# A change to a kernel

A Trainium2 kernel in raw Bass. Each change is traced through the code before it is run; then its result is given, and at the end why.

## The inputs

From the reference program:

~~~python
D_MODEL = 1024
BATCH = 1
SEQ = 512
DEPTH = 2
DEC_BATCH = 8
DEC_SEQ = 8
PAST_LEN = 2048
PAGE_SIZE = 128
HEAD_DIM = 64
MIX_WIDTH = 3 * D_MODEL // 4
MEM_WIDTH = D_MODEL - MIX_WIDTH
MEM_HEADS = MEM_WIDTH // HEAD_DIM
N_MEM = 256
N_HEADS = MIX_WIDTH // HEAD_DIM
KV_HEADS = 4
GROUP = N_HEADS // KV_HEADS
KV_WIDTH = KV_HEADS * HEAD_DIM
CONV_WIDTH = 3
CMP_BLOCK = 32
CMP_STRIDE = 16
SEL_BLOCK = 64
N_SEL = 16
WINDOW = 512
ROT_DIM = HEAD_DIM // 4
ROPE_THETA = 500000.0
NORM_EPS = 1e-6
FORCE_BONUS = 1e4
Q_BLOCK = 64
N_CONV_LAYERS = (DEPTH + 1) // 2
N_NSA_LAYERS = DEPTH // 2
CONV_SPLITS = (MEM_WIDTH, MEM_WIDTH, MIX_WIDTH, MIX_WIDTH, MIX_WIDTH, MIX_WIDTH)
NSA_SPLITS = (MEM_WIDTH, MEM_WIDTH, MIX_WIDTH) + (KV_WIDTH,) * 6 + (3 * N_HEADS, MIX_WIDTH)
CONV_IN = sum(CONV_SPLITS)
NSA_IN = sum(NSA_SPLITS)
kernel_name = 'hybrid_shortconv_nsa_memory_decoder_step'
_drawn_inputs = setup_inputs
def setup_inputs(seed: int = 0) -> dict:
    key = jax.random.key(seed)
    ks = jax.random.split(key, 24)
    f32 = jnp.float32
    n_pages = PAST_LEN // PAGE_SIZE
    n_used = DEC_BATCH * n_pages
    n_pool = n_used + max(1, n_used // 4)
    w_keep = min(WINDOW, PAST_LEN)
    def nrm(k, shape, s=1.0):
        return s * jax.random.normal(k, shape, f32)
    page_table = jax.random.permutation(ks[6], n_pool)[:n_used].reshape(DEC_BATCH, n_pages).astype(jnp.int32)
    return {
        'x_prompt': nrm(ks[0], (BATCH, SEQ, D_MODEL)),
        'x_sample': nrm(ks[1], (DEC_BATCH, DEC_SEQ, D_MODEL)),
        'mem_prompt': nrm(ks[2], (BATCH, N_MEM, D_MODEL)),
        'cache_mem_kv': nrm(ks[3], (DEPTH, DEC_BATCH, N_MEM, 2, MEM_HEADS, HEAD_DIM)),
        'cache_cmp_kv': nrm(ks[4], (N_NSA_LAYERS, n_pool, PAGE_SIZE, 2, KV_HEADS, HEAD_DIM)),
        'cache_sel_kv': nrm(ks[5], (N_NSA_LAYERS, n_pool, PAGE_SIZE, 2, KV_HEADS, HEAD_DIM)),
        'page_table': page_table,
        'state_conv': nrm(ks[7], (N_CONV_LAYERS, DEC_BATCH, CONV_WIDTH - 1, MIX_WIDTH)),
        'state_win_kv': nrm(ks[8], (N_NSA_LAYERS, DEC_BATCH, w_keep, 2, KV_HEADS, HEAD_DIM)),
        'norm_g': 1.0 + nrm(ks[9], (DEPTH, D_MODEL), 0.1),
        'final_norm_g': 1.0 + nrm(ks[10], (D_MODEL,), 0.1),
        'mem_norm_g': 1.0 + nrm(ks[11], (DEPTH, D_MODEL), 0.1),
        'w_mem_kv': nrm(ks[12], (DEPTH, D_MODEL, 2 * MEM_WIDTH), D_MODEL ** -0.5),
        'w_in_conv': nrm(ks[13], (N_CONV_LAYERS, D_MODEL, CONV_IN), D_MODEL ** -0.5),
        'conv_w': nrm(ks[14], (N_CONV_LAYERS, CONV_WIDTH, MIX_WIDTH), CONV_WIDTH ** -0.5),
        'w_in_nsa': nrm(ks[15], (N_NSA_LAYERS, D_MODEL, NSA_IN), D_MODEL ** -0.5),
        'cmp_pos_w': (CMP_BLOCK ** -0.5) * (1.0 + nrm(ks[16], (N_NSA_LAYERS, 2, CMP_BLOCK, HEAD_DIM), 0.2)),
        'cmp_phi': nrm(ks[17], (N_NSA_LAYERS, 2, HEAD_DIM, HEAD_DIM), HEAD_DIM ** -0.5),
        'w_out': nrm(ks[18], (DEPTH, D_MODEL, D_MODEL), D_MODEL ** -0.5),
    }
def setup_inputs(seed=0):
    import zlib
    import numpy as np
    out = dict(_drawn_inputs(seed))
    spreads = {}
    factors = {'cache_sel_kv': 4.319}
    for name, (base, spread) in spreads.items():
        noise = np.random.default_rng([zlib.crc32(name.encode()), seed]).standard_normal(out[name].shape)
        drawn = base * np.exp(spread * noise) if base else spread * noise
        out[name] = jnp.asarray(drawn.astype(out[name].dtype))
    for name, factor in factors.items():
        out[name] = (out[name] * factor).astype(out[name].dtype)
    return out
~~~

## The kernel

This version passes the check below. Parts that the changes do not touch are left out, as marked.

~~~python
from contextlib import ExitStack
import numpy as np
import concourse.bass as bass
from concourse import mybir
F32 = mybir.dt.float32
I32 = mybir.dt.int32
ALU = mybir.AluOpType
ACT = mybir.ActivationFunctionType
AX = mybir.AxisListType.X
D = 1024
KD = D // 128
SEQ = 512
NB, NT = 8, 8
NS = NB * NT
PT = SEQ // 128
# ... lines 16 to 69 left out
for _n, _w in [("ident", 128), ("causal", 128), ("cmp_add", 128), ("cmp_mul", 128), ("same_gt", 128),
# ... lines 71 to 96 left out
    else:
        NSA_WORK += [(_n, "full", t, (t,)) for t in range(TT)]
C0_BLOCKS = 4
SILUS = 8
MEM_TURNS = [("k", 0), ("k", 1), ("p", 0), ("p", 1), ("k", 2), ("k", 3), ("p", 2), ("p", 3), ("k", 4), ("k", 5),
             ("p", 4), ("p", 5), ("s", 0), ("p", 6), ("p", 7), ("k", 6), ("k", 7), ("s", 1), ("s", 2), ("s", 3)]
def mem_taker(kind, i):
    return "A" if kind == "k" or i % 2 else "D"
# ... lines 105 to 110 stand in the diff
    def value(self, each, plus, base=0):
        rest = base + each * self.n + plus
        if isinstance(self.i, int):
            return self.i * self.per * each + rest
        assert rest > 0
        return self.i * (self.per * each) + rest
    def at(self, stride, plus=0):
        return self.i * (self.per * stride) + (self.n * stride + plus)
class Links:
# ... lines 120 to 126 left out
    def link(self, ins):
        self.did(ins)
        self.settle()
# ... lines 130 to 134 left out
def build(nc, I, O):
    ctx = ExitStack()
    with ctx:
# ... lines 138 to 141 left out
        PS = ctx.enter_context(nc.psum_tensor("PS", [128, 8, 512], F32))
        gates_dram = nc.dram_tensor("gates_scratch", [NS, 36], F32, kind="Internal").ap()
# ... lines 144 to 176 left out
        P1.append(at(20992, 1280).rearrange("p (t c) -> p t c", t=TT))
# ... lines 178 to 194 left out
        QT = at(26112, 3072).rearrange("p (r g c) -> p r g c", r=3, g=2)
# ... lines 196 to 213 left out
        SP = [at(2560 * n, 2560) for n in range(3)]
        PT_ = [at(13312 + 2560 * n, 2560) for n in range(2)]
        FUT = at(7680, 512)
        CSP = at(12288, 512)
        CPT = at(12800, 512)
# ... lines 219 to 300 left out
        pa_s, pa_m, pa_p, pa_n, pa_t, pa_ca, pa_cd, pa_v, pa_mix = [
            sem("pa_" + n) for n in ("scored", "max", "probs", "normed", "p_turned", "copied_act", "copied_dve",
                                     "values", "mixed")]
        pc_s, pc_m, pc_p, pc_n, pc_t, pc_c = [
            sem("pc_" + n) for n in ("scored", "shifted", "probs", "normed", "p_turned", "copied")]
# ... lines 306 to 341 left out
            return 2 * (x % 2) + gg
        def p_blocks(b):
            if b < 2:
                return [(b, ti, 0, 128 * ti) for ti in range(PT)]
            if b < 4:
                return [(b - 2, ti, 1, 128 * (ti - 1)) for ti in range(1, PT)] + [(b - 2, 3, 3, 384)]
            return [(gg, ti, 2, 256 * gg + 128 * (ti - 2)) for gg in range(2) for ti in (2, 3)]
        def p_column(gg, j):
# ... lines 350 to 356 stand in the diff
        def mem_turn(kind, i):
            return MEM_TURNS.index((kind, i))
        def mem_bank(kind, i):
            return 4 + mem_turn(kind, i) % 2
        def mem_took(l, n):
            who = mem_taker(*MEM_TURNS[n])
            each = [mem_taker(*w) for w in MEM_TURNS]
            return mt_a if who == "A" else mt_d, l * each.count(who) + each[:n + 1].count(who)
# ... lines 365 to 393 left out
        def _(sp):
# ... lines 395 to 502 left out
            sp.wait_ge(pa_t, BANKS_OF_P * (UNITS - 2))
            quad_load(sp, 0, 2, range(2), sa_lo)
            sp.wait_ge(pa_t, BANKS_OF_P * (UNITS - 1))
            quad_load(sp, 0, 3, range(2), sa_lo)
            sp.wait_ge(pa_s, PT * UNITS)
# ... lines 508 to 537 left out
        def _(pool):
# ... lines 539 to 607 left out
            pool.wait_ge(pa_t, BANKS_OF_P * (UNITS - 2))
            quad_load(pool, 0, 2, range(2, 4), sa_hi)
            pool.wait_ge(pa_t, BANKS_OF_P * (UNITS - 1))
# ... lines 611 to 621 left out
        def _(act):
# ... lines 623 to 650 left out
            for l in range(2):
                for m in range(2):
                    act.wait_ge(product, 2 * l + m + 1)
                    nc.scalar.copy(MKV[l][:, m, :], PS[:, 2 * l + m, :]).then_inc(kv_taken, 1)
            for l in range(2):
                act.wait_ge(kt_turned, l + 1)
                nc.scalar.copy(KTm[l].rearrange("p g m -> p (g m)"), PS[:, 4 + l, :]).then_inc(kt_taken, 1)
# ... lines 658 to 668 left out
            def copy_rows(b):
                for r in range(2):
                    act.wait_ge(cp_sum, 2 * b + r + 1)
                    nc.scalar.copy(CR[r], PS[:, 6 + r, :]).then_inc(cp_rows, 1)
# ... lines 673 to 676 left out
            def keep_blocks(b):
                act.wait_ge(cp_phi, b + 1)
                nc.scalar.copy(KC[:, :, b, 0:NC], PS[:, 7, 0:256].rearrange("p (g n) -> p g n", g=2)[:, :, 0:NC])
                nc.scalar.copy(VC[0:NC, b, :], PS[0:NC, 7, 256:512]).then_inc(cp_took, 1)
            for c in range(CT):
# ... lines 682 to 691 left out
                nc.scalar.copy(Cb[:, 384:576], PS[:, 4, 0:192]).then_inc(c_copied, 1)
# ... lines 693 to 707 left out
            def mem_act(l):
# ... lines 709 to 714 left out
                def exps(n):
                    T, pr = l * PT + n, n % 2
                    act.wait_ge(ma_m, 2 * (T + 1))
                    if n >= 2:
                        act.wait_ge(ma_t, 2 * (T - 1))
                    for h in range(4):
                        nc.scalar.activation(Pm[pr][:, h, :], PS[:, 2 * pr + h % 2, 256 * (h // 2):256 * (h // 2) + 256],
                                             ACT.Exp, bias=rs(60 + 8 * pr + h, 61 + 8 * pr + h),
                                             accum_out=rs(76 + 8 * pr + h, 77 + 8 * pr + h)).then_inc(ma_p, 1)
                def keys(b):
# ... lines 725 to 727 left out
                    nc.scalar.copy(KTb[l][b % 4].rearrange("p g m -> p (g m)"), PS[:, mem_bank("k", b), :]).then_inc(mt_a, 1)
                def probs(i):
                    n, g = i // 2, i % 2
                    act.wait_ge(ma_t, 2 * PT * l + i + 1)
                    nc.scalar.copy(PTm[l][g][:, :, 128 * n:128 * n + 128],
# ... lines 733 to 742 left out
                def sample_probs(p):
# ... lines 744 to 746 left out
                    nc.scalar.copy(SPTm[l][p % 2], PS[:, mem_bank("s", p), :]).then_inc(mt_a, 1)
                exps(0)
                keys(0)
                keys(1)
                exps(1)
# ... lines 752 to 754 left out
                exps(2)
                sample_exps(0)
                probs(3)
                exps(3)
# ... lines 759 to 781 left out
            for e, (n, kind, i, banks) in enumerate(NSA_WORK):
                c = CHUNK_ORDER[n]
                act.wait_ge(product, PBASE[B_N] + e + 1)
                if kind == "gate":
# ... lines 786 to 789 left out
                elif kind == "half":
                    if i < PT:
                        ins = nc.scalar.copy(P1[c][:, i, :], PS[:, i, 0:256])
                    else:
                        nc.scalar.copy(P1[c][0:NS, i, 0:128], PS[0:NS, i, 0:128])
                        ins = nc.scalar.copy(P1[c][0:NS, i, 128:256], PS[NS:128, i, 0:128])
                elif i < PT:
                    ins = nc.scalar.copy(P1[c][:, i, :], PS[:, i, :])
                else:
                    nc.scalar.copy(P1[c][0:NS, i, 0:256], PS[0:NS, i, 0:256])
                    ins = nc.scalar.copy(P1[c][0:NS, i, 256:512], PS[NS:128, i, 0:256])
# ... lines 801 to 815 left out
            for j in range(10):
                act.wait_ge(r_turned, j + 1)
                if j < 6:
                    nc.scalar.activation(QT[:, j // 2, j % 2, :], PS[:, j % 4, :], ACT.Copy, scale=-SCALE).then_inc(r_took, 1)
                else:
                    K = (KTs, KTw)[(j - 6) // 2]
                    nc.scalar.copy(K[:, j % 2, :], PS[:, j % 4, :]).then_inc(r_took, 1)
            act.wait_ge(cp_sum, PAGE_TILES // 2 + PT)
            nc.scalar.copy(CRp[0:NCP, :], PS[0:NCP, 2, :]).then_inc(cp_rows, 1)
            act.wait_ge(cp_turned, NB + 1)
            nc.scalar.copy(BLp[:, :, 0:NCP], PS[:, 3, :].rearrange("p (s c) -> p s c", s=4)[:, :, 0:NCP]
# ... lines 827 to 829 left out
            for gg in range(2):
                nc.scalar.copy(KCp[64 * gg:64 * gg + 64, :, 32 * gg:32 * gg + NCP],
                               PS[64 * gg:64 * gg + 64, 5, 0:256].rearrange("p (g n) -> p g n", g=2)[:, :, 0:NCP])
            for h in range(KVH):
                ins = nc.scalar.copy(VCp[32 * h:32 * h + NCP, h // 2, 64 * (h % 2):64 * (h % 2) + 64],
                                     PS[0:NCP, 5, 256 + 64 * h:320 + 64 * h])
            ins.then_inc(cp_took, 1)
            def cmp_exps(r):
                act.wait_ge(pc_m, r + 1)
                nc.scalar.activation(CSP, CSP, ACT.Exp, scale=-1.0).then_inc(pc_p, 1)
            def cmp_copy(r):
# ... lines 841 to 847 stand in the diff
                ti = KEY_TILES[0][i]
                nk, o = 128 * (ti + 1), KEY_TILES[1][ti]
                act.wait_ge(pa_m, 4 * u + i + 1)
                for gg in range(2):
                    S = SP[u % 3][:, 1280 * gg + o:1280 * gg + o + nk]
                    c = 4 * gg + ti
                    ins = nc.scalar.activation(S, S, ACT.Exp, bias=unit_stats(u, "max")[:, c:c + 1], scale=-1.0,
                                               accum_out=unit_stats(u, "sum")[:, c:c + 1])
                ins.then_inc(pa_p, 1)
            def copies(u, b):
                g = BANKS_OF_P * u + b
# ... lines 859 to 872 stand in the diff
                copies(u, 2)
                exps(u + 2, 1)
                exps(u + 2, 2)
                exps(u + 2, 3)
                if u % 4 == 1 and u // 4 < 2:
                    cmp_exps(u // 4 + 1)
                if u % 4 == 3 and u // 4 < 2:
                    cmp_copy(u // 4 + 1)
            def front(t, prev):
                def took(first, last):
                    for j in range(first, last):
                        act.wait_ge(sa_ft, t.value(10, j + 1, base=START.sa_ft))
                        if j < 8:
                            nc.scalar.copy(skv(t.at(1), j // 2)[:, 2 * (j % 2):2 * (j % 2) + 2, 0:256],
                                           PS[:, 6 + j % 2, :].rearrange("p (q c) -> p q c", q=2)).then_inc(sa_fa, 1)
                        else:
                            nc.scalar.copy(SWKT[:, j - 8, :], PS[:, 6 + j % 2, :]).then_inc(sa_fa, 1)
# ... lines 890 to 913 left out
            def back(t, fronts):
                for j in range(0, 6, 2):
                    act.wait_ge(sa_bt, t.value(6, j + 1, base=START.sa_bt))
                    act.wait_ge(sa_used, t.value(6, j - 1, base=START.sa_used))
                    nc.scalar.copy(SPT[0], PS[:, 6, :].rearrange("p (s c) -> p s c", s=4)).then_inc(sa_ba, 1)
# ... lines 919 to 925 left out
        def _(pe):
            def mm(out, lhsT, rhs, start=True, stop=True):
                return nc.tensor.matmul(out, lhsT, rhs, start=start, stop=stop, skip_group_check=True)
            def turn(out, in_):
                return nc.tensor.transpose(out, in_, ident[0:in_.shape[0], 0:in_.shape[0]])
            pe.wait_ge(const_in, 48)
            def norm_turns(first, count):
                for j in range(first, first + count):
                    pe.wait_ge(scaled, j + 1)
                    for half in range(2):
# ... lines 936 to 938 left out
                        for k in range(4):
                            ins = turn(PS[:, n % 4, 128 * k:128 * k + 128],
# ... lines 941 to 944 left out
            for l in range(2):
                pe.wait_ge(w_in[l], 16)
                for m in range(2):
                    for k in range(KD):
                        ins = mm(PS[:, 2 * l + m, :], memT[l][:, k, 128 * m:128 * m + 128], W[l][:, k, :],
                                 k == 0, k == KD - 1)
                    ins.then_inc(product, 1)
            for l in range(2):
                pe.wait_ge(kv_taken, 2 * (l + 1))
                for g in range(2):
                    for m in range(2):
                        ins = turn(PS[:, 4 + l, 256 * g + 128 * m:256 * g + 128 * m + 128],
                                   MKV[l][:, m, 128 * g:128 * g + 128])
                ins.then_inc(kt_turned, 1)
            def chunk(src, Wb, taken, beside=None):
                for t in range(TT):
                    if taken is not None:
                        pe.wait_ge(*taken(t))
                    for k in range(KD):
                        if t < PT:
                            ins = mm(PS[:, t, :], src[:, k, 128 * t:128 * t + 128], Wb[:, k, :], k == 0, k == KD - 1)
                        else:
                            for h in range(2):
                                ins = mm(PS[64 * h:64 * h + 64, t, 0:256], src[:, k, SEQ:SEQ + NS],
# ... lines 969 to 976 left out
            for i in range(C0_BLOCKS):
                for k in range(KD):
                    mm(PS[:, 2 * i, 0:384], W[0][:, k, 128 * i:128 * i + 128], HT[:, k, 0:384], k == 0, k == KD - 1)
                    ins = mm(PS[:, 2 * i + 1, 0:192], W[0][:, k, 128 * i:128 * i + 128], HT[:, k, 384:576], k == 0,
# ... lines 981 to 983 left out
            def sums(A, Bp, p, tiles, per, name, out):
                n, o = per * tiles, per * (tiles - 1 - p)
                mm(out, C(name)[:, o:o + n], A, p == 0, False)
                mm(out, C(name)[:, o + 1:o + 1 + n], Bp, False, p == tiles - 1).then_inc(cp_sum, 1)
            def turn_blocks(rows, bank, nch):
                for s in range(4):
                    ins = turn(PS[:, bank, 128 * s:128 * s + nch], rows[0:nch, 128 * s:128 * s + 128])
                ins.then_inc(cp_turned, 1)
            def phi(BL, bank, nch):
                for g in range(2):
                    mm(PS[:, bank, 128 * g:128 * g + nch], S("phi_k"), BL[:, g, 0:nch])
                for g in range(2):
                    ins = mm(PS[0:nch, bank, 256 + 128 * g:384 + 128 * g], BL[:, 2 + g, 0:nch], S("phi_v"))
                ins.then_inc(cp_phi, 1)
            def page_sums(T):
# ... lines 999 to 1006 left out
                for tp in range(2):
                    for m in range(2):
                        p = 64 * tp + 32 * m
                        ins = mm(PS[p:p + 32, 6 + r, :], C("chunk4")[:, o:o + 32], rows_of(T - 1 + tp)[m])
# ... lines 1011 to 1047 left out
            def mem_pe(l):
# ... lines 1049 to 1052 left out
                def scores(n):
                    T, pr = l * PT + n, n % 2
                    if n >= 2:
                        pe.wait_ge(ma_p, 4 * (T - 1))
                    for h in range(4):
                        o = 64 * (h % 2)
                        ins = mm(PS[:, 2 * pr + h % 2, 256 * (h // 2):256 * (h // 2) + 256],
                                 MQT[l][o:o + 64, h // 2, 128 * n:128 * n + 128], KTm[l][o:o + 64, h // 2, :])
                    ins.then_inc(ma_s, 1)
# ... lines 1062 to 1070 left out
                def values(g):
                    pe.wait_ge(*mem_took(l, mem_turn("p", 6 + g)))
                    if g == 0:
                        pe.wait_ge(ma_p, 4 * PT * (l + 1))
                    for m in range(2):
                        for hh in range(2):
                            h = 256 + 128 * g + 64 * hh
                            ins = mm(PS[64 * hh:64 * hh + 64, g, :], MKV[l][:, m, h:h + 64], PTm[l][g][:, 2 * hh + m, :],
                                     m == 0, m == 1)
                    ins.then_inc(ma_o, 1)
# ... lines 1081 to 1101 left out
                def sample_turns(p):
                    pe.wait_ge(ms_p, NB // 2 * l + p + 1)
                    bank_free("s", p)
                    for i in range(2):
                        for m in range(2):
                            c = 128 * (2 * i + m)
                            ins = turn(PS[:, mem_bank("s", p), c:c + 128], SPs[l][(2 * p + i) % 4][:, 128 * m:128 * m + 128])
                    ins.then_inc(ms_t, 1)
                def sample_values(p):
# ... lines 1111 to 1113 left out
                    for i in range(2):
                        b = 2 * p + i
                        pe.wait_ge(ms_vin[b % 4], 32 * l + 16 * (b // 4 + 1))
                        for m in range(2):
                            for h in range(4):
                                c = 128 * (2 * i + m) + 32 * h
                                ins = mm(PS[32 * h:32 * h + 32, 2, 64 * b:64 * b + 64], SPTm[l][p % 2][:, c:c + 32],
                                         MCv[b % 4][:, m, 64 * h:64 * h + 64], m == 0, m == 1)
                    ins.then_inc(ms_o, 1)
                scores(0)
                scores(1)
# ... lines 1125 to 1128 left out
                scores(2)
# ... lines 1130 to 1134 left out
                scores(3)
# ... lines 1136 to 1146 left out
                values(0)
                values(1)
# ... lines 1149 to 1157 left out
                for b in range(NB):
                    ins = turn(PS[0:HD, 4 + b // 4, 128 * (b % 4):128 * (b % 4) + 128], SOm[l][:, b, :])
# ... lines 1160 to 1180 left out
            for e, (n, kind, i, banks) in enumerate(NSA_WORK):
# ... lines 1182 to 1189 left out
                for k in range(KD):
                    first, last = k == 0, k == KD - 1
                    if kind == "gate":
                        o = 128 * i if CHUNK_ORDER[n] == 0 else 256 + 128 * (i - 2) if i < 4 else 128 * (i - 4)
                        mm(PS[:, banks[0], 0:384], W[w][:, k, o:o + 128], HT[:, k, 0:384], first, last)
                        ins = mm(PS[:, banks[1], 0:192], W[w][:, k, o:o + 128], HT[:, k, 384:576], first, last)
                    else:
                        wide = 512 if kind == "full" else 256
                        if i < PT:
                            ins = mm(PS[:, i, 0:wide], HT[:, k, 128 * i:128 * i + 128], W[w][:, k, 0:wide], first, last)
                        else:
                            for h in range(2):
                                ins = mm(PS[64 * h:64 * h + 64, i, 0:wide // 2], HT[:, k, SEQ:SEQ + NS],
# ... lines 1203 to 1206 left out
            for j in range(TT):
                for k in range(KD):
                    ins = mm(PS[:, 5, 36 * j:36 * j + 36], HT[:, k, 128 * j:128 * j + 128], Wg[:, k, :], k == 0, k == KD - 1)
# ... lines 1210 to 1216 left out
            for j in range(10):
                if j >= 4:
                    pe.wait_ge(r_took, j - 3)
                for t in range(PT):
# ... lines 1221 to 1225 left out
                    ins = turn(PS[:, j % 4, 128 * t:128 * t + 128], src)
                ins.then_inc(r_turned, 1)
            for j in range(6):
                r, g = j // 2, j % 2
                src = P1[1 + r // 2][0:NS, PT, 256 * (r % 2) + 128 * g:256 * (r % 2) + 128 * g + 128]
                ins = turn(PS[:, 6, 64 * j:64 * j + 64], src)
            ins.then_inc(r_turned, 1)
            for j in range(4):
                src = P1[3 + j // 2][0:NS, PT, 256 + 128 * (j % 2):384 + 128 * (j % 2)]
                ins = turn(PS[:, 7, 64 * j:64 * j + 64], src)
            ins.then_inc(r_turned, 1)
            pe.wait_ge(r_took, 10)
            for p in range(PT):
                pe.wait_ge(cp_ra, NB * NTL + p + 1)
                pe.wait_ge(cp_rb, NB * NTL + p + 1)
                sums(PA[p % 2], PB[p % 2], p, PT, 8, "chunk", PS[0:8 * PT, 2, :])
            pe.wait_ge(cp_rows, 2 * NB + 1)
            turn_blocks(CRp, 3, NCP)
# ... lines 1244 to 1261 stand in the diff
                    return
                r, gp, s = unit(u)
                x, ti = 4 * u + i, KEY_TILES[0][i]
                nk = 128 * (ti + 1)
                if x >= 2:
                    pe.wait_ge(pa_m, x - 1)
                for gg in range(2):
                    o = 64 * gg
                    ins = mm(PS[:, score_bank(x, gg), 0:nk], QT[o:o + 64, r, gp, 128 * ti:128 * ti + 128],
                             (KTs, KTw)[s][o:o + 64, gp, 0:nk])
                ins.then_inc(pa_s, 1)
# ... lines 1273 to 1283 stand in the diff
                if s == 0:
                    pe.wait_ge(pc_c, r + 1)
# ... lines 1286 to 1293 stand in the diff
                        ins = mm(PS[64 * gg:64 * gg + 64, 6, 128 * j:512], P1[4 + s][:, j, h:h + 64],
                                 PT_[u % 2][:, c:c + n], False, s == 1 and j == PT - 1)
                ins.then_inc(pa_v, 1)
# ... lines 1297 to 1321 stand in the diff
                pe.wait_ge(sa_ba, t.value(3, -3, base=START.sa_ba))
                pe.wait_ge(sa_bd, t.value(3, -3, base=START.sa_bd))
                for j in range(10):
                    if j >= 2:
                        pe.wait_ge(sa_fa if FRONT[j - 2] == "A" else sa_fd, front_value(t, j - 2))
                    if j < 8:
                        if j % 2 == 0:
                            places = 2 if j else 3
                            pe.wait_ge(sa_lo[j // 2][number % places], 32 * (number // places + 1))
                            pe.wait_ge(sa_hi[j // 2][number % places], 32 * (number // places + 1))
                        for q in range(2):
                            for g in range(2):
                                ins = turn(PS[:, 6 + j % 2, 256 * q + 128 * g:256 * q + 128 * g + 128],
                                           skv(number, j // 2)[:, 2 * (j % 2) + q, 128 * g:128 * g + 128])
                    else:
                        if j == 8:
                            pe.wait_ge(sa_w[number % 3], 16 * (number // 3 + 1))
                        for p in range(4):
                            ins = turn(PS[:, 6 + j % 2, 128 * p:128 * p + 128], SWI[number % 3][:, p, 128 * (j - 8):128 * (j - 7)])
                    ins.then_inc(sa_ft, 1)
                    if j == 1:
                        pe.wait_ge(sa_new, t.value(1, 0))
                        for g in range(2):
                            ins = mm(PS[:, 5, 0:NC], QZ[:, g, number, :],
                                     KC[:, g, bass.ds(t.at(1), 1), 0:NC].rearrange("p a n -> p (a n)"), g == 0, g == 1)
                        ins.then_inc(sa_cs, 1)
                    if j == 7:
                        pe.wait_ge(sa_cn, t.value(1, 1))
                        mm(PS[:, 5, 384:384 + NC], C("same_gt"), SPC[n][:, 0:NC]).then_inc(sa_imp, 1)
            def out_turn(number):
                pe.wait_ge(sa_mix, number)
                turn(PS[0:HD, 1, 0:128], SO).then_inc(sa_y, 1)
            def middle(t):
# ... lines 1355 to 1360 left out
                def four(lower, upper):
                    for gp in range(2):
                        for o, parts in ((0, lower), (1, upper)):
                            g, p = 2 * gp + o, 64 * o
                            for bank, c, w, K in parts:
                                ins = mm(PS[32 * g:32 * g + 32, bank, c:c + w],
                                         QZ[p:p + 64, gp, number, 32 * g:32 * g + 32], K(p, gp))
# ... lines 1368 to 1371 left out
                def part(c):
                    return [(c, 0, 512, lambda p, gp: skv(number, c)[p:p + 64, :, 128 * gp:128 * gp + 128])]
                def new(s):
                    return 5, 128 + 64 * s, 64, lambda p, gp: Kn[p:p + 64, s, gp, :]
                both([(4, 0, 512, lambda p, gp: SWKT[p:p + 64, gp, :])], [new(0), new(1)]).then_inc(sa_part, 1)
# ... lines 1377 to 1381 left out
            def back(t, fronts):
# ... lines 1383 to 1391 left out
                def turns(j):
                    if j < 2:
                        pe.wait_ge(sa_fa, t.value(FRONT.count("A"), FRONT.count("A") * fronts + j - 1))
                    pe.wait_ge(sa_ba if j % 2 == 0 else sa_bd, t.value(3, j // 2, base=START.sa_ba))
                    for q, (p, _, _, _, _) in enumerate(tiles[4 * j:4 * j + 4]):
                        ins = turn(PS[0:p.shape[1], 6 + j % 2, 128 * q:128 * q + 128], p)
                    ins.then_inc(sa_bt, 1)
                pe.wait_ge(sa_p, t.value(3, 2, base=START.sa_p))
                turns(0)
                pe.wait_ge(sa_p, t.value(3, 3, base=START.sa_p))
                for j in range(6):
                    if j < 5:
                        turns(j + 1)
                    pe.wait_ge(sa_ba if j % 2 == 0 else sa_bd, t.value(3, j // 2 + 1, base=START.sa_ba))
                    for q, (p, v, out, first, last) in enumerate(tiles[4 * j:4 * j + 4]):
                        for g in range(KVH):
                            ins = mm(out[32 * g:32 * g + 32], SPT[j % 2][0:p.shape[1], q, 32 * g:32 * g + 32],
# ... lines 1409 to 1419 left out
        def _(dve):
            lk = Links(dve, dve_links)
            tt, tcopy, ts = nc.vector.tensor_tensor, nc.vector.tensor_copy, nc.vector.tensor_scalar
# ... lines 1423 to 1429 left out
            def take_h(j, outs):
                for half in range(2):
                    n = 2 * j + half
                    dve.wait_ge(h_turned, n + 1)
                    for dst, g in outs:
                        ins = tt(dst[:, 4 * half:4 * half + 4, :],
# ... lines 1436 to 1440 left out
            lk.link(nc.vector.memset(at(25856, 256), 0.0))
            for r in range(2):
                for tp in range(2):
                    for m in range(2):
# ... lines 1445 to 1447 left out
                        ins = tcopy(SEL[r][p:p + 32, first + skip:first + 32], ident[p:p + 32, p + skip:p + 32])
# ... lines 1449 to 1455 left out
            def page_tile(T):
# ... lines 1457 to 1461 left out
                tt(tile_view(made[0]), tile_view(PG[T % 2]), tile_pos("tile_pos0"), ALU.mult).then_inc(cp_a, 1)
                tt(tile_view(made[1]), tile_view(PG[T % 2]), tile_pos("tile_pos1"), ALU.mult).then_inc(cp_b, 1)
                dve.wait_ge(cp_a, T + 1)
                tt(made[0][:, 0:1024], made[0][:, 0:1024], made[0][:, 1024:2048], ALU.add).then_inc(cp_half, 1)
                dve.wait_ge(cp_b, T + 1)
                tt(made[1][:, 0:1024], made[1][:, 0:1024], made[1][:, 1024:2048], ALU.add).then_inc(cp_half, 1)
# ... lines 1468 to 1470 left out
                tt(rows[0], made[0][:, 0:512], made[0][:, 512:1024], ALU.add).then_inc(cp_ra, 1)
                dve.wait_ge(cp_half, 2 * T + 2)
                tt(rows[1], made[1][:, 0:512], made[1][:, 512:1024], ALU.add).then_inc(cp_rb, 1)
# ... lines 1474 to 1480 left out
            for c in range(CT):
# ... lines 1482 to 1501 left out
                tcopy(CS[:, 18 * c:18 * c + 2], Up[:, 512:514]).then_inc(state_kept, 1)
# ... lines 1503 to 1516 left out
                tt(Y[:, 384:576], Y[:, 384:576], PS[:, 5, 0:192], ALU.mult).then_inc(b_used, 1)
# ... lines 1518 to 1525 left out
            def mem_dve(l, YT):
# ... lines 1527 to 1531 left out
                lk.link(nc.vector.memset(QZm[l], 0.0))
                tcopy(QZm[l][:, :, :, 0:NT], MQT[l][:, :, SEQ:SEQ + NS].rearrange("p g (b t) -> p g b t", b=NB)
# ... lines 1534 to 1541 left out
                def norm(n):
                    T, pr = l * PT + n, n % 2
                    w = rs(92 + 4 * pr, 96 + 4 * pr)
                    dve.wait_ge(ma_p, 4 * (T + 1))
                    lk.link(nc.vector.reciprocal(w, rs(76 + 8 * pr, 80 + 8 * pr)))
                    for h in range(4):
                        ins = ts(Pm[pr][:, h, :], Pm[pr][:, h, :], w[:, h:h + 1], None, ALU.mult)
                    ins.then_inc(ma_n, 1)
                def probs(i):
                    n, g = i // 2, i % 2
                    dve.wait_ge(ma_t, 2 * PT * l + i + 1)
                    tcopy(PTm[l][g][:, :, 128 * n:128 * n + 128],
# ... lines 1554 to 1558 left out
                def sample_probs(p):
# ... lines 1560 to 1562 left out
                    tcopy(SPTm[l][p % 2], PS[:, mem_bank("s", p), :]).then_inc(mt_d, 1)
                def gated(g):
                    dve.wait_ge(ma_o, 2 * l + g + 1)
                    tt(YT[:, g, 0:SEQ], PS[:, g, :], MGT[l][:, g, 0:SEQ], ALU.mult).then_inc(ma_done, 1)
                maxes(0)
                maxes(1)
                norm(0)
                probs(0)
                maxes(2)
                norm(1)
# ... lines 1573 to 1575 left out
                norm(2)
# ... lines 1577 to 1579 left out
                norm(3)
# ... lines 1581 to 1587 left out
                lk.link(nc.vector.reciprocal(rs(104, 112), rs(104, 112)))
                dve.wait_ge(ms_o, NB // 2 * (l + 1))
                tt(SOm[l], PS[:, 2, :].rearrange("p (b d) -> p b d", b=NB), bc(rs(104, 112), HD), ALU.mult).then_inc(ms_n, 1)
                dve.wait_ge(ms_y, l + 1)
                for h in range(4):
                    o, g = 64 * (h % 2), h // 2
                    ins = tt(YT[o:o + 64, g, SEQ:SEQ + NS].rearrange("p (b t) -> p b t", b=NB),
# ... lines 1595 to 1598 left out
            def add_out(first, l):
                for n in range(2):
                    for t in range(TT):
# ... lines 1602 to 1604 left out
                        if t < PT:
                            xs = X[:, t, 512 * n:512 * n + 512]
                            tt(xs, xs, PS[:, t, :], ALU.add).then_inc(out_added, 1)
                        else:
                            for h in range(2):
                                xs = X[0:NS, t, 512 * n + 256 * h:512 * n + 256 * h + 256]
                                ins = tt(xs, xs, PS[NS * h:NS * h + NS, t, 0:256], ALU.add)
# ... lines 1612 to 1614 left out
            def finish(t):
# ... lines 1616 to 1619 left out
                lk.link(nc.vector.reciprocal(q, q))
# ... lines 1621 to 1640 left out
            for g in range(KVH):
                o, gp = 64 * (g % 2), g // 2
                for r in range(GRP):
                    ins = ts(QZ[o:o + 64, gp, :, 32 * g + 8 * r:32 * g + 8 * r + 8],
                             PS[o:o + 64, 6, 64 * (2 * r + gp):64 * (2 * r + gp) + 64].rearrange("p (b t) -> p b t", b=NB),
# ... lines 1646 to 1648 left out
            tcopy(Kn.rearrange("p s g n -> p (s g n)"), PS[:, 7, 0:256]).then_inc(r_spread, 2)
            for p in range(PT):
                if p >= 2:
                    dve.wait_ge(cp_sum, PAGE_TILES // 2 + p - 1)
                tt(heads(PA[p % 2][:, 0:256]), heads(P1[2][:, p, 256:512]), row_pos("pos0", 0), ALU.mult)
                tt(heads(PA[p % 2][:, 256:512]), heads(P1[3][:, p, 0:256]), row_pos("pos0", 1), ALU.mult
# ... lines 1655 to 1659 left out
            lk.did(nc.vector.memset(FUT[:, 0:384], 0.0))
            lk.link(ts(FUT[:, 384:512], C("causal"), -1.0, None, ALU.mult))
            def each(ap):
                return ap.rearrange("p (t g n) -> p t g n", t=PT, g=KVH)
            def seen(name):
                return C(name).rearrange("p (t n) -> p t n", t=PT).unsqueeze(2).to_broadcast([128, PT, KVH, 32])
            def cmp_shift(r):
                low = rs(300, 316).rearrange("p (t g) -> p t g", t=PT)
# ... lines 1668 to 1674 stand in the diff
                total, w = [rs(o, o + 16).rearrange("p (t g) -> p t g", t=PT) for o in (316, 332)]
                dve.wait_ge(pc_p, r + 1)
                lk.link(tt(each(CSP), each(CSP), seen("cmp_mul"), ALU.mult))
                lk.link(nc.vector.tensor_reduce(total, each(CSP), AX, ALU.add))
                lk.link(ts(w, total, 1e-30, None, ALU.max))
                lk.link(nc.vector.reciprocal(w, w))
                lk.link(tt(w, w, Gate[:, 0:PT, 4 * r:4 * r + 4], ALU.mult))
                tt(each(CSP), each(CSP), bc(w, 32), ALU.mult).then_inc(pc_n, 1)
            def lows(u, i):
                if u >= UNITS:
                    return
                x, ti = 4 * u + i, KEY_TILES[0][i]
                nk, o = 128 * (ti + 1), KEY_TILES[1][ti]
                dve.wait_ge(pa_s, x + 1)
                if u >= 3:
                    dve.wait_ge(pa_t, BANKS_OF_P * (u - 2))
                    dve.wait_ge(pa_n, 2 * (u - 2))
                for gg in range(2):
                    c = 4 * gg + ti
                    ins = causal_add(SP[u % 3][:, 1280 * gg + o:1280 * gg + o + nk], PS[:, score_bank(x, gg), 0:nk],
                                     FUT[:, 512 - nk:512], 1.0, 3e38, ALU.add, ALU.min, unit_stats(u, "max")[:, c:c + 1])
                ins.then_inc(pa_m, 1)
            def norm(u):
                if u >= UNITS:
                    return
                r, gp, s = unit(u)
                w = unit_stats(u, "weight")
                w3 = w.rearrange("p (g t) -> p g t", g=2)
                c = 12 * (s + 1) + 4 * r + 2 * gp
                dve.wait_ge(pa_p, 4 * (u + 1))
                lk.link(ts(w, unit_stats(u, "sum"), 1e-30, None, ALU.max))
                lk.link(nc.vector.reciprocal(w, w))
                lk.link(tt(w3, w3, Gate[:, 0:PT, c:c + 2].rearrange("p t g -> p g t"), ALU.mult))
                for gg in range(2):
                    for ti in range(PT):
                        o = 1280 * gg + KEY_TILES[1][ti]
                        S = SP[u % 3][:, o:o + 128 * (ti + 1)]
                        ins = ts(S, S, w[:, 4 * gg + ti:4 * gg + ti + 1], None, ALU.mult)
                    ins.then_inc(pa_n, 1)
            def copies(u, b):
                g = BANKS_OF_P * u + b
# ... lines 1716 to 1733 stand in the diff
                if u >= 2 and u % 2 == 0:
                    mix(u // 2 - 1)
                copies(u, 3)
# ... lines 1737 to 1744 stand in the diff
            def front(t, prev):
                n = t.n % 2
                def took(j):
                    dve.wait_ge(sa_ft, t.value(10, j + 1, base=START.sa_ft))
                    tcopy(skv(t.at(1), j // 2)[:, 2 * (j % 2):2 * (j % 2) + 2, 0:256], PS[:, 6 + j % 2, :].rearrange("p (q c) -> p q c", q=2)
                          ).then_inc(sa_fd, 1)
                def cmp_max():
                    dve.wait_ge(sa_cs, t.value(1, 1))
# ... lines 1753 to 1759 left out
                lk.link(ts(rs(155, 156), rs(141, 142), 1e-30, None, ALU.max))
                lk.link(nc.vector.reciprocal(rs(155, 156), rs(155, 156)))
# ... lines 1762 to 1765 left out
                lk.link(tcopy(SIMP[:, 1:1 + NC], PS[:, 5, 384:384 + NC]))
                lk.link(tt(SCH, SIMP[:, 1:129], SIMP[:, 0:128], ALU.add))
                lk.link(nc.vector.tensor_reduce(SSC[:, 0:NSB - 1], SCH.rearrange("p (n c) -> p n c", c=4), AX, ALU.add))
                lk.link(tt(SS2[:, 0:NSB], SSC[:, 0:NSB], C("forced")[:, 0:NSB], ALU.add))
                for k in range(2):
                    step_dve()
                    lk.link(nc.vector.max(SM8, SS2[:, 0:NSB]))
                    step_dve()
                    lk.link(nc.vector.match_replace(SS2[:, 0:NSB], SM8, SS2[:, 0:NSB], -1.0))
                ts(SMB[:, 0:NSB], SS2[:, 0:NSB], 0.0, NEG, ALU.is_ge, ALU.mult).then_inc(sa_mask, 1)
            def masks(t, cmp_max):
# ... lines 1777 to 1781 left out
                lk.did(tcopy(SNM, cst[:, bass.ds(t.at(-NT, CONST["new_add"][0] + NT * (NB - 1)), 64)]))
                lk.link(tt(PS[:, 4, 0:8], PS[:, 4, 0:8], C("win_add"), ALU.add))
# ... lines 1784 to 1786 left out
                lk.link(nc.vector.tensor_reduce(rs(147, 148), PS[:, 4, :], AX, ALU.max))
# ... lines 1788 to 1806 left out
            def back(t, fronts):
                def took(j):
# ... lines 1809 to 1811 left out
                    tcopy(SPT[1][:, 0:k, :], PS[:, 7, 0:128 * k].rearrange("p (s c) -> p s c", s=k)).then_inc(sa_bd, 1)
                took(1)
                dve.wait_ge(sa_p, t.value(3, 3, base=START.sa_p))
                lk.link(tt(rs(153, 154), rs(153, 154), rs(154, 155), ALU.add))
                lk.link(ts(rs(156, 158), rs(152, 154), 1e-30, None, ALU.max))
                lk.link(nc.vector.reciprocal(rs(156, 158), rs(156, 158)))
                gr = Grow[:, bass.ds(t.at(1), 1), :].squeeze(1)
                lk.did(tcopy(rs(170, 173), gr))
                lk.link(tt(rs(158, 160), rs(156, 158), gr[:, 1:3], ALU.mult))
# ... lines 1821 to 1823 left out
                lk.link(ts(SO, PS[:, 1, 0:HD], rs(170, 171), None, ALU.mult))
                took(5)
                dve.wait_ge(sa_used, t.value(6, 6, base=START.sa_used))
                lk.link(stt(SO, PS[:, 1, HD:2 * HD], rs(159, 160), SO, ALU.mult, ALU.add))
                stt(SO, PS[:, 0, 0:HD], rs(158, 159), SO, ALU.mult, ALU.add).then_inc(sa_mix, 1)
                dve.wait_ge(sa_y, t.value(1, 1, base=START.sa_y))
                for g in range(KVH):
                    o, gp = 64 * (g % 2), g // 2
                    ins = tcopy(HT[o:o + 64, 2 + gp:7 + gp:2, bass.ds(t.at(NT, SEQ), NT)],
# ... lines 1833 to 1840 left out
            lk.link(nc.vector.memset(SSC, 0.0))
            sample_phase(front, middle, back)
            dve.wait_ge(sa_done, START.sa_done + NB)
            tt(HT[:, 2:8, SEQ:SEQ + NS], HT[:, 2:8, SEQ:SEQ + NS], ZT[:, :, SEQ:SEQ + NS], ALU.mult).then_inc(sz_done, 1)
# ... lines 1845 to 1852 left out
def pair_value(t, each):
    return t.i * each + (t.n // 2 + 1) * each
def constants():
# ... lines 1856 to 1863 left out
    seen = (16 * np.arange(32)[None, None, :] + 31 <= q_pos).reshape(128, 128)
    put("cmp_add", np.where(seen, 0.0, NEG))
    put("cmp_mul", seen)
# ... lines 1867 to 1947 left out
~~~

## The check

Each version is built for the chip and then run in the instruction-level simulator with its race detector on. The run must end, and the outputs must be finite and agree with the reference within bounds. A version can fail by a data race, a semaphore race, a deadlock, NaN or inf, wrong values, a read of memory that it has not written, or a refusal by the build. The simulator fills memory that was never written with NaN and refuses most reads of bytes that still belong to an earlier tile.

## Change 1, to the kernel above

~~~diff
--- before.py
+++ after.py
@@ -105,6 +105,16 @@
 KEY_TILES = [(3, 2, 1, 0), (0, 128, 384, 768)]
 UNITS = 2 * GRP * 2
 BANKS_OF_P = 5
+ACT_COPIES = 3
+P_USERS = [("cmp_scores", 0)]
+for _u in range(UNITS):
+    P_USERS += [("turns", BANKS_OF_P * _u + _b) for _b in range(BANKS_OF_P)]
+    if _u in (0, 3, 7):
+        P_USERS.append(("cmp_turns", (_u + 1) // 4))
+    if _u in (1, 4):
+        P_USERS.append(("cmp_scores", 1 + _u // 4))
+def p_bank(*user):
+    return (4, 5, 7)[P_USERS.index(user) % 3]
 class Turn:
     def __init__(self, i, n, per):
         self.i, self.n, self.per = i, n, per
@@ -350,7 +360,14 @@
             return (512 * gg, 1024 + 512 * gg, 2048 + 256 * gg, 1408 + 512 * gg)[j]
         def copied(g):
             u, b = g // BANKS_OF_P, g % BANKS_OF_P
-            return (pa_ca, 3 * u + b + 1) if b < 3 else (pa_cd, 2 * u + b - 2)
+            rest = BANKS_OF_P - ACT_COPIES
+            return (pa_ca, ACT_COPIES * u + b + 1) if b < ACT_COPIES else (pa_cd, rest * u + b - ACT_COPIES + 1)
+        def p_released(*user):
+            i = P_USERS.index(user)
+            if i < 3:
+                return None
+            kind, n = P_USERS[i - 3]
+            return {"turns": lambda: copied(n), "cmp_scores": lambda: (pc_m, n + 1), "cmp_turns": lambda: (pc_c, n + 1)}[kind]()
         def unit_stats(u, what):
             o = 200 + 32 * (u % 3) + {"max": 0, "sum": 8, "weight": 16}[what]
             return rs(o, o + 8)
@@ -841,7 +858,7 @@
                 act.wait_ge(pc_t, r + 1)
                 if r:
                     act.wait_ge(pa_v, 4 * r - 1)
-                nc.scalar.copy(CPT, PS[:, 7, :]).then_inc(pc_c, 1)
+                nc.scalar.copy(CPT, PS[:, p_bank("cmp_turns", r), :]).then_inc(pc_c, 1)
             def exps(u, i):
                 if u >= UNITS:
                     return
@@ -859,14 +876,21 @@
                 act.wait_ge(pa_t, g + 1)
                 if u >= 2:
                     act.wait_ge(pa_v, u - 1)
-                nc.scalar.copy(PT_[u % 2][:, 512 * b:512 * b + 512], PS[:, 4 + g % 2, :]).then_inc(pa_ca, 1)
+                nc.scalar.copy(PT_[u % 2][:, 512 * b:512 * b + 512], PS[:, p_bank("turns", g), :]).then_inc(pa_ca, 1)
             for i in range(PT):
                 exps(0, i)
             cmp_exps(0)
+            copies(0, 0)
+            copies(0, 1)
             for i in range(PT):
                 exps(1, i)
+            for b in range(2, ACT_COPIES):
+                copies(0, b)
+            exps(2, 0)
             cmp_copy(0)
-            for u in range(UNITS):
+            for i in range(1, PT):
+                exps(2, i)
+            for u in range(1, UNITS):
                 copies(u, 0)
                 copies(u, 1)
                 exps(u + 2, 0)
@@ -1244,18 +1268,22 @@
             pe.wait_ge(cp_cols, NB + 1)
             phi(BLp, 5, NCP)
             pe.wait_ge(cp_took, NB + 1)
+            def p_turn(*user):
+                if p_released(*user):
+                    pe.wait_ge(*p_released(*user))
+                return p_bank(*user)
             def cmp_scores(r):
-                if r:
-                    pe.wait_ge(pc_c, r)
+                bank = p_turn("cmp_scores", r)
                 for ti in range(PT):
                     for gp in range(2):
-                        ins = mm(PS[:, 7, 128 * ti + 64 * gp:128 * ti + 64 * gp + 64], QT[:, r, gp, 128 * ti:128 * ti + 128],
+                        ins = mm(PS[:, bank, 128 * ti + 64 * gp:128 * ti + 64 * gp + 64], QT[:, r, gp, 128 * ti:128 * ti + 128],
                                  KCp[:, gp, :])
                 ins.then_inc(pc_s, 1)
             def cmp_turns(r):
                 pe.wait_ge(pc_n, r + 1)
+                bank = p_turn("cmp_turns", r)
                 for ti in range(PT):
-                    ins = turn(PS[:, 7, 128 * ti:128 * ti + 128], CSP[:, 128 * ti:128 * ti + 128])
+                    ins = turn(PS[:, bank, 128 * ti:128 * ti + 128], CSP[:, 128 * ti:128 * ti + 128])
                 ins.then_inc(pc_t, 1)
             def scores(u, i):
                 if u >= UNITS:
@@ -1273,11 +1301,10 @@
             def turns(u, b):
                 g = BANKS_OF_P * u + b
                 pe.wait_ge(pa_n, 2 * u + (1 if b in (0, 2) else 2))
-                if g >= 2:
-                    pe.wait_ge(*copied(g - 2))
+                bank = p_turn("turns", g)
                 for gg, ti, j, c in p_blocks(b):
                     o = 1280 * gg + KEY_TILES[1][ti] + 128 * j
-                    ins = turn(PS[:, 4 + g % 2, c:c + 128], SP[u % 3][:, o:o + 128])
+                    ins = turn(PS[:, bank, c:c + 128], SP[u % 3][:, o:o + 128])
                 ins.then_inc(pa_t, 1)
             def values(u):
                 r, gp, s = unit(u)
@@ -1286,8 +1313,8 @@
                     if u:
                         pe.wait_ge(pa_mix, u // 2)
                     mm(PS[:, 6, :], VCp[:, gp, :], CPT, True, False)
-                pe.wait_ge(pa_ca, 3 * (u + 1))
-                pe.wait_ge(pa_cd, 2 * (u + 1))
+                pe.wait_ge(pa_ca, ACT_COPIES * (u + 1))
+                pe.wait_ge(pa_cd, (BANKS_OF_P - ACT_COPIES) * (u + 1))
                 for j in range(PT):
                     for gg in range(2):
                         h, c, n = 128 * gp + 64 * gg, p_column(gg, j), 512 - 128 * j
@@ -1297,25 +1324,35 @@
             for i in range(PT):
                 scores(0, i)
             cmp_scores(0)
-            for i in range(PT):
-                scores(1, i)
+            scores(1, 0)
+            scores(1, 1)
+            turns(0, 0)
+            turns(0, 1)
+            scores(1, 2)
+            scores(1, 3)
+            turns(0, 2)
+            turns(0, 3)
+            scores(2, 0)
+            scores(2, 1)
+            turns(0, 4)
             cmp_turns(0)
-            for u in range(UNITS):
+            scores(2, 2)
+            scores(2, 3)
+            for u in range(1, UNITS):
                 turns(u, 0)
                 turns(u, 1)
                 scores(u + 2, 0)
                 scores(u + 2, 1)
-                if u:
-                    values(u - 1)
+                values(u - 1)
                 turns(u, 2)
                 turns(u, 3)
                 scores(u + 2, 2)
                 scores(u + 2, 3)
                 turns(u, 4)
-                if u % 4 == 0 and u // 4 < 2:
-                    cmp_scores(u // 4 + 1)
-                if u % 4 == 3 and u // 4 < 2:
-                    cmp_turns(u // 4 + 1)
+                if u in (1, 4):
+                    cmp_scores(1 + u // 4)
+                if u in (3, 7):
+                    cmp_turns((u + 1) // 4)
             values(UNITS - 1)
             def front(t, prev):
                 n, number = t.n % 2, t.at(1)
@@ -1668,7 +1705,7 @@
                 dve.wait_ge(pc_s, r + 1)
                 if r:
                     dve.wait_ge(pc_t, r)
-                lk.link(tt(each(CSP), each(PS[:, 7, :]), seen("cmp_add"), ALU.subtract))
+                lk.link(tt(each(CSP), each(PS[:, p_bank("cmp_scores", r), :]), seen("cmp_add"), ALU.subtract))
                 lk.link(nc.vector.tensor_reduce(low, each(CSP), AX, ALU.min))
                 tt(each(CSP), each(CSP), bc(low, 32), ALU.subtract).then_inc(pc_m, 1)
             def cmp_norm(r):
@@ -1716,18 +1753,25 @@
                 dve.wait_ge(pa_t, g + 1)
                 if u >= 2:
                     dve.wait_ge(pa_v, u - 1)
-                tcopy(PT_[u % 2][:, 512 * b:512 * b + 512], PS[:, 4 + g % 2, :]).then_inc(pa_cd, 1)
+                tcopy(PT_[u % 2][:, 512 * b:512 * b + 512], PS[:, p_bank("turns", g), :]).then_inc(pa_cd, 1)
             def mix(p):
                 dve.wait_ge(pa_v, 2 * (p + 1))
                 tt(HT[:, 2 + p, 0:SEQ], PS[:, 6, :], ZT[:, p, 0:SEQ], ALU.mult).then_inc(pa_mix, 1)
             for i in range(PT):
                 lows(0, i)
             cmp_shift(0)
+            norm(0)
             for i in range(PT):
                 lows(1, i)
-            norm(0)
+            copies(0, 3)
             cmp_norm(0)
-            for u in range(UNITS):
+            norm(1)
+            lows(2, 0)
+            lows(2, 1)
+            copies(0, 4)
+            lows(2, 2)
+            lows(2, 3)
+            for u in range(1, UNITS):
                 norm(u + 1)
                 lows(u + 2, 0)
                 lows(u + 2, 1)
@@ -1737,8 +1781,8 @@
                 lows(u + 2, 2)
                 lows(u + 2, 3)
                 copies(u, 4)
-                if u % 4 == 1 and u // 4 < 2:
-                    cmp_shift(u // 4 + 1)
+                if u in (1, 4):
+                    cmp_shift(1 + u // 4)
                 if u % 4 == 2 and u // 4 < 2:
                     cmp_norm(u // 4 + 1)
             mix(5)
~~~

### Trace

1. Hunks in order.
- Top level: `ACT_COPIES = 3`, a list `P_USERS` of every PE user of three rotating PSUM banks, and `p_bank` mapping list index mod 3 to banks 4, 5, 7.
- `copied` is rewritten with `ACT_COPIES`; the new `p_released(user)` gives the semaphore and value of the user three places earlier.
- ACT `cmp_copy` and `copies` read `p_bank`; the ACT prologue is reordered, unit 0 is unrolled, and the loop starts at u=1.
- PE: `p_turn` waits and picks the bank; `cmp_scores`, `cmp_turns` and `turns` use it. `values` gets the same counts by name. The prologue is unrolled, and `cmp_scores` moves to u = 1, 4.
- DVE: `cmp_shift` and `copies` read `p_bank`; the prologue is reordered, and `cmp_shift(2)` moves from u=5 to u=4.

2. List against PE issue order. GROUP is 3, so UNITS = 12. Indices: cmp_scores 0 at 0; g0..4 at 1..5; cmp_turns 0 at 6; g5..9 at 7..11; cmp_scores 1 at 12; g10..14 at 13..17; g15..19 at 18..22; cmp_turns 1 at 23; g20..24 at 24..28; cmp_scores 2 at 29; g25..39 at 30..44; cmp_turns 2 at 45; g40..59 at 46..65. PE calls `cmp_scores(0)`, turns 0..4, `cmp_turns(0)`, then the loop with `cmp_scores(1 + u // 4)` at 1 and 4 and `cmp_turns((u + 1) // 4)` at 3 and 7, each after `turns(u, 4)`. The orders are identical, and every key exists, so `index` never raises.

3. Is a bank overwritten before its reader is done? User i waits for the reader of i-3, and the reader of i-6 is covered because i-3 waited for it. `copied(3)` = (pa_cd, 2·0+3-3+1 = 1) and `copied(4)` = (pa_cd, 2); `copied(5)` = (pa_ca, 4). These agree with ACT taking b 0..2 and DVE b 3..4 in order. For cmp_scores the release is pc_m, incremented by the last op of `cmp_shift`; its PSUM read comes first and is closed by `lk.link`. For cmp_turns it is pc_c, on the copy itself. Each increment sits on the reading instruction or after a linked one, so same-bank conflicts are ordered.

4. The first three users have no release wait. Index 0 takes bank 4, index 1 bank 5, index 2 bank 7. Bank 5 was last written by `phi(BLp, 5, NCP)` and read by ACT; `pe.wait_ge(cp_took, NB + 1)` precedes. Bank 7 held Kn, read by DVE `tcopy(Kn...)`; turns(0,1) waits `pa_n` 2, produced much later on the same DVE queue. Bank 4 is now written earlier than before, by cmp_scores(0). Its printed earlier readers are the ACT copies `P1[c][0:NS, i, ...]` in the NSA loop; ACT is strict FIFO per the Trainium skill's PSUM page, and PE has waited `r_took` 10, whose increments ACT issues after them. The P1 rows are also inputs of PE's row-tile transposes. The bank choice of the gate items is left out, but their printed loop is also on ACT before r_took.

5. Prologue deadlock check, PE.
- scores(0,·), cmp_scores(0), then scores(1,0) and (1,1) need pa_m 3, 4.
- turns(0,0), (0,1) need pa_n 1, 2.
- scores(1,2), (1,3) need pa_m 5, 6.
- turns(0,2) needs pc_m 1; turns(0,3) needs pa_ca 1.
- scores(2,0), (2,1) need pa_m 7, 8.
- turns(0,4) needs pa_ca 2; cmp_turns(0) needs pc_n 1 and pa_ca 3.
- scores(2,2), (2,3) need pa_m 9, 10.

6. DVE: lows(0) gives pa_m 4; cmp_shift(0) gives pc_m 1; norm(0) needs pa_p 4 and gives pa_n 2; lows(1) needs pa_s 5..8, the last two after turns(0,0..1), which pa_n 2 has freed. copies(0,3) needs pa_t 4, which needs pa_ca 1 from ACT. cmp_norm(0) needs pc_p 1; norm(1) needs pa_p 8; lows(2,0..1) need pa_s 9, 10; copies(0,4) needs pa_t 5; lows(2,2..3) need pa_s 11, 12.

7. ACT: exps(0), cmp_exps(0) (pc_m 1), copies(0,0), (0,1) at pa_t 1, 2; exps(1) at pa_m 5..8; copies(0,2) at pa_t 3; exps(2,0) at pa_m 9; cmp_copy(0) at pc_t 1; exps(2,1..3). Could exps(2,0) block cmp_copy in a ring? pa_m 9 needs norm(1), which needs pa_p 8 (exps(1), already issued), and copies(0,3), which needs pa_t 4, needing only pa_ca 1. cmp_turns(0) needs nothing after exps(2,0). scores(2,2) needs pa_m 9, available. No ring exists.

8. Trip u=1. turns(1,0), (1,1) need pa_cd 1, 2 and pa_n 3, 4. scores(3,0..1) need pa_m 11, 12. values(0) needs pc_c 1, pa_ca 3, pa_cd 2, all from the prologue. turns(1,2) is index 9, released by cmp_turns 0: pc_c 1. turns(1,3), (1,4) need pa_ca 4, 5 from copies(1,0), (1,1), which wait only pa_t 6, 7. cmp_scores(1) needs pa_ca 6, from copies(1,2). DVE cmp_shift(1) follows copies(1,4), after which pc_s 2 comes without DVE help. ACT cmp_exps(1) then gets pc_m 2. This trip closes.

9. Trips 2 to 4. turns(2,2) is index 15 and needs pc_m 2, which DVE gives at the end of its trip 1. mix(0) needs pa_v 2 from values(1), placed before turns(2,2). values(2) needs pa_mix 1 and is in trip 3. cmp_norm(1) at DVE trip 2 needs pc_p 2 from ACT trip 1. cmp_turns(1) at trip 3 needs pa_ca 12, from copies(3,2). cmp_copy(1) needs pa_v 3, values(2), issued in that trip. turns(4,2) is index 26 and needs pc_c 2, at the end of ACT trip 3.

10. The moved `cmp_shift(2)` at u=4: does it overwrite CSP while still needed? It waits `pc_t` 2, so cmp_turns(1) has read CSP. pc_s 3 comes from cmp_scores(2) at PE trip 4, freed by copies(4,2) on ACT. cmp_exps(2) stays at ACT trip 5, cmp_norm(2) at DVE trip 6, cmp_turns(2) at PE trip 7. turns(5,2), index 32, needs pc_m 3. The sequence on CSP keeps its order.

11. SBUF rotation. SP[2] is written by lows(2) with no earlier unit there; lows(3) waits pa_t 5 and pa_n 2 before SP[0]. PT_ slots: copies(0) and copies(1) are first users, and from u=2 `pa_v` u-1 guards. CPT for r=1 is guarded by pa_v 3. `values` reads PT_ after pa_ca 3(u+1) and pa_cd 2(u+1), unchanged totals. Could the earlier copies(0,0) meet older contents of PT_'s bytes? It waits pa_t 1, which follows PE's cp_took wait and DVE's norm(0), so it is ordered behind the printed compression work.

12. End. Indices 63, 64, 65 are g57..59 in banks 4, 5, 7. Bank 7 is now busy late, and the sample phase's front writes banks 6 and 7. values(11) on PE waits pa_ca 36 and pa_cd 24, so all copies have read before `front`. The pa_t thresholds 50 and 55 used by the loads keep meaning units 0..9 and 0..10 turned.

13. Operands stay legal: transposes and matmuls write fp32 PSUM, one bank each, and ACT or DVE evacuates. cmp_scores pieces use disjoint columns of one bank with single-matmul groups, so clearing bits does no harm. The `pa_` and `pc_` semaphores each keep a single incrementing engine.

14. Weighing: no conflict, ring or stale read was found. The riskiest new access is cmp_scores(0) into bank 4 without a release wait, closed for ACT's reads by `pe.wait_ge(r_took, 10)` and ACT's order; next is bank 7 at the sample phase, closed by the waits in `values`. The forecast is a pass, with some remaining doubt from the left-out gate banks.

Verdict before the run: it passes the check (chance of passing: 87 in 100).

### Result

The version passed the check. It also gave the right result on a Trainium2 chip.

## Why change 1 passed

A near version deadlocked:

~~~text
DeadlockException: Deadlock detected!
simulate(): machine quiescent with 13 timeline(s) still parked — deadlock:
  Core 0: PE waits for DVE, DVE waits for PE.
  Core 0: PE is stuck at I-7527 (Matmult, kernel.py:954): pc_shifted (Sem193) is 2 and must be >= 3. DVE I-11104 (TensorTensor, kernel.py:1710) would add 1, but comes 17 instructions after I-11083, where DVE is stuck.
  Core 0: DVE is stuck at I-11083 (EventSemaphore, just before kernel.py:1756): pa_p_turned (Sem187) is 27 and must be >= 29. PE I-7530 (Matmult, kernel.py:954) would add 1, but comes 3 instructions after I-7527, where PE is stuck; 32 more instructions would add to it.
[cut]
~~~

From that version to this one:

~~~diff
--- before.py
+++ after.py
@@ -1782,6 +1782,6 @@
                 lows(u + 2, 3)
                 copies(u, 4)
-                if u % 4 == 1 and u // 4 < 2:
-                    cmp_shift(u // 4 + 1)
+                if u in (1, 4):
+                    cmp_shift(1 + u // 4)
                 if u % 4 == 2 and u // 4 < 2:
                     cmp_norm(u // 4 + 1)
~~~

The place where the near version breaks is the release of a rotating bank by `cmp_shift(2)`. `P_USERS` puts `("cmp_scores", 2)` at index 29, after `turns(4, 4)`. Index 32 is `turns(5, 2)` in the same bank. `p_released` makes it wait for `(pc_m, n + 1)`, which is 3, and only `cmp_shift(2)` on DVE adds the third increment. DVE must therefore issue that shift before it blocks on a turn from index 32 or later.

`if u in (1, 4):` with `cmp_shift(1 + u // 4)` puts it at the end of DVE trip 4, ahead of `copies(5, 3)`. It can run there: the bank of `cmp_scores(2)` waits only for `copies(4, 2)`, which is on ACT, and `cmp_turns(1)`, whose pc_t the shift also waits for, is in PE trip 3.

The near version kept `if u % 4 == 1 and u // 4 < 2:`, so the shift came at the end of trip 5, behind `copies(5, 3)`, which waits for pa_t 29. Its message fits. PE at I-7527 has pc_shifted 2 and needs 3. DVE at I-11083 has pa_p_turned 27 and needs 29. The third pc_shifted comes from I-11104, 17 instructions after that wait. I-7530, the fourth transpose of `turns(5, 2)`, would add the 28th pa_t. The rule, from the code: an engine in order must issue a release before any wait that depends on it.

The trace in hindsight. One sentence of step 4 is too narrow: the copies into `P1` are not all of the printed earlier readers of bank 4, since the copies into `KTm` and `Cb` on ACT and `add_out` on DVE read it too. Step 10 comes closest to deciding the case: "turns(5,2), index 32, needs pc_m 3" recounts correctly, and it places `cmp_shift(2)` at DVE trip 4. It tests that move only for overwriting CSP and does not say that `copies(5, 3)`, one trip later, would close a ring. The last step names bank 4 under `cmp_scores(0)` as the riskiest access, not this one. Step 4 rests partly on left-out gate banks, and step 11 on left-out uses of the SBUF bytes; the run and the chip show right results for both, though the pass proves no order on the chip.

To carry over. When scratch banks move to a shared rotation with releases from several engines, find for each user the later user that waits on its release, and check that the releasing engine issues it before any wait that needs that later user.
